# A change to a kernel

A Trainium2 kernel in raw Bass. Each change is traced through the code before it is run; then its result is given, and at the end why.

## The inputs

From the reference program:

~~~python
D_MODEL = 1024
BATCH = 1
SEQ = 2048
DEPTH = 1
CHUNK = 64
CONV_WIDTH = 3
D_CONV = D_MODEL
HEAD_DIM = 64
N_HEADS = D_MODEL // HEAD_DIM
D_RWKV = N_HEADS * HEAD_DIM
DECAY_RANK = 64
AAA_RANK = 64
VMIX_RANK = 32
GATE_RANK = 128
N_EXPERTS = 32
N_GROUPS = 8
EXPERTS_PER_GROUP = N_EXPERTS // N_GROUPS
TOP_K = 2
D_EXPERT = 512
M_BLK = 128
NORM_EPS = 1e-6
LN_X_EPS = 64e-5
N_PLAIN = 3 * D_CONV + 2 * D_MODEL
N_SHIFT = 3 * D_RWKV + DECAY_RANK + AAA_RANK + GATE_RANK
N_IN = N_PLAIN + N_SHIFT
kernel_name = 'hybrid_conv_rwkv7_grouped_moe_trunk'
_drawn_inputs = setup_inputs
def setup_inputs(seed: int = 0) -> dict:
    key = jax.random.key(seed)
    ks = jax.random.split(key, 32)
    f32 = jnp.float32
    nrm = lambda k, shape, scale: jax.random.normal(k, shape, f32) * scale
    inv = lambda n: float(n) ** -0.5
    return {
        'x': nrm(ks[0], (BATCH, SEQ, D_MODEL), 1.0),
        'c': nrm(ks[1], (BATCH, D_MODEL), 1.0),
        'w_ada': nrm(ks[2], (DEPTH, D_MODEL, 6 * D_MODEL), 0.5 * inv(D_MODEL)),
        'b_ada': nrm(ks[3], (DEPTH, 6 * D_MODEL), 0.01),
        'norm1_gain': 1.0 + nrm(ks[4], (DEPTH, D_MODEL), 0.05),
        'norm2_gain': 1.0 + nrm(ks[5], (DEPTH, D_MODEL), 0.05),
        'w_in': nrm(ks[6], (DEPTH, D_MODEL, N_IN), inv(D_MODEL)),
        'token_mu': jax.random.uniform(ks[7], (DEPTH, N_SHIFT), f32),
        'conv_w': nrm(ks[8], (DEPTH, CONV_WIDTH, D_CONV), inv(CONV_WIDTH)),
        'w0': jnp.linspace(-6.0, -1.0, D_RWKV, dtype=f32)[None, :] + nrm(ks[9], (DEPTH, D_RWKV), 0.1),
        'decay_up': nrm(ks[10], (DEPTH, DECAY_RANK, D_RWKV), 0.1 * inv(DECAY_RANK)),
        'a0': nrm(ks[11], (DEPTH, D_RWKV), 0.1),
        'aaa_up': nrm(ks[12], (DEPTH, AAA_RANK, D_RWKV), 0.5 * inv(AAA_RANK)),
        'gate_up': nrm(ks[13], (DEPTH, GATE_RANK, D_RWKV), inv(GATE_RANK)),
        'k_k': 0.85 + nrm(ks[14], (DEPTH, D_RWKV), 0.05),
        'k_a': 1.0 + nrm(ks[15], (DEPTH, D_RWKV), 0.05),
        'r_k': nrm(ks[16], (DEPTH, N_HEADS, HEAD_DIM), 0.1),
        'ln_x_w': 1.0 + nrm(ks[17], (DEPTH, D_RWKV), 0.05),
        'ln_x_b': nrm(ks[18], (DEPTH, D_RWKV), 0.01),
        'vmix_down': nrm(ks[19], (DEPTH - 1, D_MODEL, VMIX_RANK), inv(D_MODEL)),
        'vmix_up': nrm(ks[20], (DEPTH - 1, VMIX_RANK, D_RWKV), inv(VMIX_RANK)),
        'v0': nrm(ks[21], (DEPTH - 1, D_RWKV), 0.1),
        'w_out': nrm(ks[22], (DEPTH, D_MODEL, D_MODEL), inv(D_MODEL)),
        'w_router': nrm(ks[23], (D_MODEL, N_EXPERTS), inv(D_MODEL)),
        'router_bias': nrm(ks[24], (N_EXPERTS,), 0.01),
        'w_expert_in': nrm(ks[25], (DEPTH, N_EXPERTS, D_MODEL, 2 * D_EXPERT), inv(D_MODEL)),
        'w_expert_out': nrm(ks[26], (DEPTH, N_EXPERTS, D_EXPERT, D_MODEL), inv(D_EXPERT)),
        'final_gain': 1.0 + nrm(ks[27], (D_MODEL,), 0.05),
    }
def setup_inputs(seed=0):
    import zlib
    import numpy as np
    out = dict(_drawn_inputs(seed))
    spreads = {}
    factors = {'decay_up': 8.0,
     'a0': 4.535,
     'k_k': 4.097,
     'k_a': 3.375,
     'ln_x_w': 3.959,
     'ln_x_b': 34.188}
    for name, (base, spread) in spreads.items():
        noise = np.random.default_rng([zlib.crc32(name.encode()), seed]).standard_normal(out[name].shape)
        drawn = base * np.exp(spread * noise) if base else spread * noise
        out[name] = __import__('jax').numpy.asarray(drawn.astype(out[name].dtype))
    for name, factor in factors.items():
        out[name] = (out[name] * factor).astype(out[name].dtype)
    return out
~~~

## The kernel

This version passes the check below. Parts that the changes do not touch are left out, as marked.

~~~python
import math
from contextlib import ExitStack
import concourse.bass as bass
from concourse import mybir
F32 = mybir.dt.float32
I32 = mybir.dt.int32
U32 = mybir.dt.uint32
ALU = mybir.AluOpType
ACT = mybir.ActivationFunctionType
AX = mybir.AxisListType
ds = bass.ds
P = 128
D = 1024
KT = D // P
T = 2048
G = 512
NG = T // G
C = 64
NC = G // C
STEPS = KT * NG
NTILE = T // P
HD = 64
NE = 32
NGRP = 8
EPG = NE // NGRP
DE = 512
NB = 64
# ... lines 28 to 55 left out
NUSE = len(PLAN)
ON_ACT = [u for u in PLAN if u[0] == "TR"]
ON_DVE = [u for u in PLAN if u[0] != "TR"]
def build(nc, io, out):
    ctx = ExitStack()
    with ctx:
        names = """consts_ready c_sig cond_ready par_rows par_T par_ready ada_done ada_row ada_T mod_ready xn_ready rw_in
        parq_step rank_done rank_carry rank_scaled rank_mixed rank_out rank_saved cleared ups_in gate_in wa_in gd_in
        par_step zdec_done zaaa_done sgT_done cum_done norm_done center_done var_done gup_done bonus_done
        proj_done sg_ready a_ready carry_saved sgT_copied ksq_ready norm_max rk_ready rkbd_ready kk_ready
# ... lines 66 to 72 stand in the diff
        ada_trip""".split()
        S = {n: ctx.enter_context(nc.semaphore(n)) for n in names}
        by_slot = "ada_w x_in mT_in x5_in x1_out xn2_out we_in xg_in y_out y8_in x8_in o_out".split()
        SL = {n: [ctx.enter_context(nc.semaphore(f"{n}{s}")) for s in range(2)] for n in by_slot}
        w_in_sem = [ctx.enter_context(nc.semaphore(f"w_{n}_in")) for n, _ in COLS]
        def sb(stack, name, shape, dt=F32):
            return stack.enter_context(nc.sbuf_tensor(name, shape, dt))
        def dram(name, shape, dt=F32):
            return nc.dram_tensor(name, shape, dt, kind="Internal").ap()
        rank_s = dram("rank_s", [2, P, T])
        merged_s = dram("merged_s", [D, T])
# ... lines 84 to 90 stand in the diff
        M0, M1 = banks[2], banks[3]
        SA, SB, SC, SD = banks[4], banks[5], banks[6], banks[7]
        RING = [SD, SA, SB, SC]
        ident = sb(ctx, "ident", [P, P])
        ones_bd = sb(ctx, "ones_bd", [P, P])
        center = sb(ctx, "center", [P, P])
        tri = sb(ctx, "tri", [P, P])
        mN = sb(ctx, "mN", [P, 192])
        m0n = sb(ctx, "m0n", [P, P])
        m0Tn = sb(ctx, "m0Tn", [P, P])
        mlev = sb(ctx, "mlev", [P, 5, P])
        PT = sb(ctx, "PT", [P, NQ, KT])
        PT2 = sb(ctx, "PT2", [P, 18])
        om2 = sb(ctx, "om2", [P, 2])
        adaT = sb(ctx, "adaT", [P, 48])
        modc = sb(ctx, "modc", [P, 4, KT])
        epsc = sb(ctx, "epsc", [P, 4])
        nz = sb(ctx, "nz", [P, NG])
        main = ctx.enter_context(ExitStack())
        p1 = ExitStack()
# ... lines 111 to 113 left out
        csig = sb(p1, "csig", [P, KT])
        cond = sb(p1, "cond", [P, KT])
        adaw = sb(p1, "adaw", [P, 2, KT, 512])
        adarow = sb(p1, "adarow", [1, 48 * P])
        ada48 = sb(p1, "ada48", [48, P])
        iop = sb(p1, "iop", [P, P], I32)
        iof = sb(p1, "iof", [P, P], I32)
# ... lines 121 to 127 left out
        p1.close()
        hT = sb(main, "hT", [P, KT, T])
        p2 = ExitStack()
# ... lines 131 to 133 left out
        p3 = ExitStack()
        wrank = sb(p3, "wrank", [P, KT, 256])
# ... lines 136 to 138 left out
        p3.close()
        p2.close()
        p4 = ExitStack()
        w = sb(p4, "w", [P, 8, KT, P])
# ... lines 143 to 179 left out
        St = sb(p4, "St", [P, 2, P])
        pcs = sb(p4, "pcs", [P, NC])
        p4.close()
        main.close()
        rk = sg
        yc, rs = yT, sq
        sgT = Pinv
        rn = cg
        g1b = sb(ctx, "g1b", [P, D])
        g2b = sb(ctx, "g2b", [P, D])
# ... lines 190 to 195 stand in the diff
        x5 = sb(p5, "x5", [P, 2, D])
        x1t = sb(p5, "x1t", [P, 2, D])
        xn2 = sb(p5, "xn2", [P, 2, D])
        sq5 = sb(p5, "sq5", [P, D])
        st5 = sb(p5, "st5", [P, 2, 4])
        h2T = sb(p5, "h2T", [P, 2, KT, P])
        wr = sb(p5, "wr", [P, KT, NE])
# ... lines 203 to 233 stand in the diff
        xT = sb(p7, "xT", [P, 2, KT, P])
        gsig = sb(p7, "gsig", [P, 2, DE])
        actb = sb(p7, "actb", [P, 2, DE])
# ... lines 237 to 242 stand in the diff
        x8 = sb(p8, "x8", [P, 2, D])
        c8 = sb(p8, "c8", [P, 2, D])
        o8 = sb(p8, "o8", [P, 2, D])
        sq8 = sb(p8, "sq8", [P, D])
        st8 = sb(p8, "st8", [P, 2, 4])
        dix = sb(p8, "dix", [P, 2, 2], U32)
        wdx = sb(p8, "wdx", [P, 2, 2])
        p8.close()
        block = ctx.enter_context(nc.Block())
# ... lines 252 to 261 left out
        e_in = io["w_expert_in"]
        e_out = io["w_expert_out"]
# ... lines 264 to 289 left out
        def _(sp):
# ... lines 291 to 302 left out
            for n in range(12):
                if n >= 2:
                    sp.wait_ge(S["ada_done"], n - 1)
                sp.dma_start(adaw[:, n % 2], w_ada[:, :, 512 * n:512 * n + 512]).then_inc(SL["ada_w"][n % 2], 16)
# ... lines 307 to 313 left out
            def load_x(n, s):
                if not last_pair_free(n):
                    sp.wait_ge(S["tr_done"], (n - 2) * 2 + 2)
                sp.dma_start(xt[:, s], x_rows[ds(n * P, P), :]).then_inc(SL["x_in"][s], 16)
# ... lines 318 to 327 left out
            def load_col(j, ct):
                sp.dma_start(w[:, j], w_cols[:, :, ds(ct * P + COLS[j][1], P)]).then_inc(w_in_sem[j], 16)
            def load_ups(ct):
                sp.dma_start(UP[0:64, 0, :], io["decay_up"][0, :, ds(ct * P, P)]).then_inc(S["ups_in"], 16)
                sp.dma_start(UP[64:128, 1, :], io["aaa_up"][0, :, ds(ct * P, P)]).then_inc(S["ups_in"], 16)
            def load_gate(ct):
                sp.dma_start(UP[:, 2, :], io["gate_up"][0, :, ds(ct * P, P)]).then_inc(S["gate_in"], 16)
# ... lines 335 to 341 left out
            def load_step(ct, g, final=False):
# ... lines 343 to 354 left out
                if not first(i):
                    sp.wait_ge(S["merged_ready"], i)
                    pct, pg = (ct, g - 1) if g else (ct - 1, NG - 1)
                    sp.dma_start(merged_s[ds(pct * P, P), pg * G:pg * G + G], mg[:, :]).then_inc(S["merged_out"], 16)
# ... lines 359 to 369 left out
            with sp.Fori(1, KT - 1) as ct:
                for g in range(NG):
                    load_step(ct, g)
            for g in range(NG):
                load_step(KT - 1, g, final=g == NG - 1)
            sp.wait_ge(S["merged_ready"], STEPS)
            sp.dma_start(merged_s[(KT - 1) * P:, (NG - 1) * G:], mg[:, :]).then_inc(S["merged_out"], 16)
            sp.wait_ge(S["merged_out"], 16 * STEPS)
# ... lines 378 to 383 left out
            sp.dma_start(brow5[0:1, 3 * D:3 * D + NE], io["router_bias"].rearrange("(o n) -> o n", o=1))\
                .then_inc(S["bcast_rows"], 16)
            mview = merged_s.rearrange("(k p) t -> p k t", p=P)
            def load5(n, s):
# ... lines 388 to 390 left out
                sp.dma_start(mT[:, s], mview[:, :, ds(n * P, P)]).then_inc(SL["mT_in"][s], 16)
                sp.dma_start(x5[:, s], x_rows[ds(n * P, P), :]).then_inc(SL["x5_in"][s], 16)
            def store5(n, s):
                sp.wait_ge(S["x1_ready"], n + 1)
                sp.dma_start(x1_s[ds(n * P, P), :], x1t[:, s]).then_inc(SL["x1_out"][s], 16)
                sp.wait_ge(S["xn2_ready"], n + 1)
                sp.dma_start(xn2_s[ds(n * P, P), :], xn2[:, s]).then_inc(SL["xn2_out"][s], 16)
            load5(0, 0)
            load5(1, 1)
            with sp.Fori(1, NTILE // 2) as h:
                for s in range(2):
                    store5(h * 2 + s - 2, s)
# ... lines 403 to 413 stand in the diff
                    sp.wait_ge(S["y2_done"], n - 1)
                e = sp.value_load(blk[0:1, ds(n, 1)], min_val=0, max_val=NE - 1)
                sp.dma_start(WI[:, s], e_in[0, ds(e, 1), :, :].rearrange("e (k p) n -> p (e k) n", p=P))\
                    .then_inc(SL["we_in"][s], 16)
                sp.dma_start(WO[:, s], e_out[0, ds(e, 1), :, :].rearrange("e (k p) n -> p (e k) n", p=P))\
                    .then_inc(SL["we_in"][s], 16)
            def store_y(n, s):
# ... lines 421 to 428 stand in the diff
                    store_y(h * 2 + s - 2, s)
            for s in range(2):
                store_y(NB - 2 + s, s)
            def load8(n, s):
                if not (isinstance(n, int) and n < 2):
                    sp.wait_ge(S["x2_ready"], n - 1)
                sp.dma_start(x8[:, s], x1_s[ds(n * P, P), :]).then_inc(SL["x8_in"][s], 16)
            def store8(n, s):
                sp.wait_ge(S["o_ready"], n + 1)
                sp.dma_start(out_rows[ds(n * P, P), :], o8[:, s]).then_inc(SL["o_out"][s], 16)
            for s in range(2):
                sp.wait_ge(SL["y_out"][s], 16 * NB // 2)
# ... lines 441 to 448 left out
            for s in range(2):
                sp.wait_ge(SL["o_out"][s], 16 * NTILE // 2)
        @block.gpsimd
        def _(pool):
            nc.gpsimd.memset(ident[:, :], 0.0).then_inc(S["patterns"], 1)
            nc.gpsimd.memset(low[:, :], 1.0).then_inc(S["patterns"], 1)
            nc.gpsimd.memset(upp[:, :], 1.0).then_inc(S["patterns"], 1)
            nc.gpsimd.iota(iop[:, :], pattern=[[0, P]], base=0, channel_multiplier=1).then_inc(S["patterns"], 1)
            nc.gpsimd.iota(iof[:, :], pattern=[[1, P]], base=0, channel_multiplier=0).then_inc(S["patterns"], 1)
            pool.wait_ge(S["patterns"], 5)
            nc.gpsimd.affine_select(out=ident[:, :], in_=ident[:, :], compare_op=ALU.not_equal, fill=1.0, base=0,
                                    pattern=[[-1, P]], channel_multiplier=1).then_inc(S["patterns"], 1)
            nc.gpsimd.affine_select(out=low[:, :], in_=low[:, :], compare_op=ALU.is_gt, fill=0.0, base=0,
# ... lines 462 to 476 stand in the diff
                           allow_small_or_imprecise_dtypes=True).then_inc(S["patterns"], 1)
            nc.gpsimd.memset(sut[:, :], 1.0).then_inc(S["patterns"], 1)
            nc.gpsimd.memset(onesq[:, :], 1.0).then_inc(S["patterns"], 1)
            pool.wait_ge(S["patterns"], 15)
# ... lines 481 to 491 stand in the diff
            for s in range(2):
                pool.wait_ge(SL["xn2_out"][s], 16 * NTILE // 2)
            def gather(n, s):
                if not (isinstance(n, int) and n < 2):
                    pool.wait_ge(SL["xg_in"][s], (n // 2) * 16)
                    pool.wait_ge(S["tr_done"], 4 * NTILE + (n - 1) * 2)
                nc.gpsimd.tensor_copy(idxs[:, s:s + 1], IDX[:, ds(n, 1)]).then_inc(S["index_col"], 1)
                pool.wait_ge(S["index_col"], n + 1)
                nc.gpsimd.tensor_tensor(gate[:, 0:1], gate[:, 1:2], gate[:, 1:2], ALU.add)
                pool.indirect_dma_start(out=xg[:, s], out_offset=None, in_=xn2_s,
                                        in_offset=bass.IndirectOffsetOnAxis(idxs[:, s:s + 1], 0))\
                    .then_inc(SL["xg_in"][s], 16)
            gather(0, 0)
            gather(1, 1)
            with pool.Fori(1, NB // 2) as h:
                for s in range(2):
                    gather(h * 2 + s, s)
            for s in range(2):
                pool.wait_ge(SL["y_out"][s], 16 * NB // 2)
            def gather8(n, s):
                if not (isinstance(n, int) and n < 2):
                    pool.wait_ge(S["y12"], n - 1)
                    pool.wait_ge(S["index_col"], NB + n - 1)
                nc.gpsimd.tensor_copy(dix[:, s, :], dest[:, :, ds(n, 1)].rearrange("p a b -> p (a b)"))\
                    .then_inc(S["index_col"], 1)
                pool.wait_ge(S["index_col"], NB + n + 1)
                nc.gpsimd.tensor_tensor(gate[:, 0:1], gate[:, 1:2], gate[:, 1:2], ALU.add)
                pool.indirect_dma_start(out=ya[:, s], out_offset=None, in_=y_s,
                                        in_offset=bass.IndirectOffsetOnAxis(dix[:, s, 0:1], 0))\
                    .then_inc(SL["y8_in"][s], 16)
                pool.indirect_dma_start(out=yb[:, s], out_offset=None, in_=y_s,
                                        in_offset=bass.IndirectOffsetOnAxis(dix[:, s, 1:2], 0))\
                    .then_inc(SL["y8_in"][s], 16)
# ... lines 525 to 530 left out
        def _(pe):
            mm, tr = nc.tensor.matmul, nc.tensor.transpose
            pe.wait_ge(S["patterns"], 6)
            pe.wait_ge(S["par_rows"], 16 * 18)
            tr(PJ[0][:, 0:112], rows1[:, :], ident[0:112, 0:112])
            tr(PJ[1][:, 0:18], rows2[:, :], ident[0:18, 0:18]).then_inc(S["par_T"], 1)
            pe.wait_ge(S["cond_ready"], 1)
            for n in range(12):
                pe.wait_ge(SL["ada_w"][n % 2], 16 * (n // 2 + 1))
# ... lines 540 to 542 left out
                for k in range(KT):
                    ins = mm(bk[0:1, :], cond[:, k:k + 1], adaw[:, n % 2, k, :], start=k == 0, stop=k == KT - 1)
                ins.then_inc(S["ada_done"], 1)
            pe.wait_ge(S["ada_trip"], 32)
            tr(SA[:, 0:48], ada48[:, :], ident[0:48, 0:48]).then_inc(S["ada_T"], 1)
            def transpose_x(n, s):
# ... lines 549 to 551 left out
                for k in range(4):
                    ins = tr(PJ[0][:, k * P:k * P + P], xt[:, s, k * P:k * P + P], ident[:, :])
# ... lines 554 to 556 left out
                for k in range(4, 8):
                    ins = tr(PJ[1][:, (k - 4) * P:(k - 3) * P], xt[:, s, k * P:k * P + P], ident[:, :])
# ... lines 559 to 563 left out
            for g in range(NG):
                for m in range(2):
                    if g:
                        pe.wait_ge(S["rank_mixed"], 2 * (g - 1) + m + 1)
                    for k in range(KT):
                        ins = mm((M0, M1)[m][:, :], wrank[:, k, m * P:m * P + P], hT[:, k, g * G:g * G + G],
                                 start=k == 0, stop=k == KT - 1)
# ... lines 571 to 573 left out
            def zdec(i):
# ... lines 575 to 578 left out
                mm(M0[:, :], UP[:, 0, :], WAc[:, :], start=True, stop=True).then_inc(S["zdec_done"], 1)
            def zaaa(i):
                if not first(i):
                    pe.wait_ge(S["branch"], i * 3 - 1)
                mm(M1[:, :], UP[:, 1, :], WAc[:, :], start=True, stop=True).then_inc(S["zaaa_done"], 1)
            def sg_transposes(i):
                pe.wait_ge(S["sg_ready"], i + 1)
                for j in range(4):
                    ins = tr(M0[:, j * P:j * P + P], sg[:, j * P:j * P + P], ident[:, :])
                ins.then_inc(S["sgT_done"], 1)
            def cum(i):
                pe.wait_ge(S["sgT_copied"], i + 1)
                pe.wait_ge(S["a_ready"], i + 1)
                for j in range(4):
                    ins = mm(M1[:, j * P:j * P + P], sgT[:, j * P:j * P + P], tri[:, :], start=True, stop=True)
                ins.then_inc(S["cum_done"], 1)
            def norm(i):
                pe.wait_ge(S["ksq_ready"], i + 1)
                mm(M0[:, :], ones_bd[:, :], sq[:, :], start=True, stop=True).then_inc(S["norm_done"], 1)
            def gup(i):
# ... lines 599 to 604 left out
                mm(M1[:, :], UP[:, 2, :], GDc[:, :], start=True, stop=True).then_inc(S["gup_done"], 1)
            def bonus(i):
# ... lines 607 to 612 left out
                mm(M0[:, :], rkbd[:, :], rk[:, :], start=True, stop=True).then_inc(S["bonus_done"], 1)
            def centred(q):
                pe.wait_ge(S["yT_copied"], q + 1)
                mm(M1[:, :], center[:, :], yT[:, :], start=True, stop=True).then_inc(S["center_done"], 1)
            def variance(q):
                pe.wait_ge(S["yc_step"], q * 2 + 2)
                mm(M0[:, :], ones_bd[:, :], sq[:, :], start=True, stop=True).then_inc(S["var_done"], 1)
# ... lines 620 to 624 left out
            def proj(i, j, between):
# ... lines 626 to 630 left out
                for k in range(KT):
                    ins = mm(PJ[j % 2][:, :], w[:, j, k, :], hT[:, k, ds(group(i) * G, G)],
                             start=k == 0, stop=k == KT - 1)
                    if k == KT - 1:
# ... lines 635 to 637 left out
            def seq_x(q, c):
# ... lines 639 to 646 left out
                mm(SA[:, 0:P], GKb[:, c, 64:192], tok[:, 0, c, :], start=True, stop=False)
                mm(SA[:, 0:P], AR[:, c, 64:192], St[:, c % 2, :], start=False, stop=True).then_inc(S["x_done"], 1)
            def seq_u(q, c):
                pe.wait_ge(S["x_copied"], q * NC + c + 1)
                mm(SA[:, 0:P], Qm[:, c, :], xs[:, :], start=True, stop=True).then_inc(S["u_done"], 1)
            def seq_sy(q, c):
# ... lines 653 to 655 left out
                mm(SB[:, 0:P], tok[:, 2, c, :], tok[:, 0, c, :], start=True, stop=False)
                mm(SB[:, 0:P], tok[:, 1, c, :], ut[:, :], start=False, stop=True).then_inc(S["s_done"], 1)
                n = 128 if c < NC - 1 else 64
                y = SC[:, c * C:c * C + n]
                mm(y, tok[:, 0, c, :], GKb[:, c, 0:n], start=True, stop=False)
                mm(y, ut[:, :], LTb[:, c, 0:n], start=False, stop=False)
                mm(y, St[:, c % 2, :], AR[:, c, 0:n], start=False, stop=True).then_inc(S["y_done"], 1)
# ... lines 663 to 675 left out
            def grams(i):
                pe.wait_ge(S["operands"], i * 5 + 4)
                for n, u in enumerate(PLAN):
# ... lines 679 to 690 left out
                    if kind == "L":
                        for c in range(4 * b, 4 * b + 4):
                            ins = mm(bk[:, (c % 4) * P:(c % 4) * P + P], AR[:, c, 64:192], Bb[:, c, :],
                                     start=True, stop=True)
                    elif kind in ("LT", "GK"):
                        if u == ("GK", 0, 0, 0):
                            pe.wait_ge(S["operands"], i * 5 + 5)
                        for z in range(2):
                            c = 4 * b + 2 * h + z
                            ins = mm(bk[:, z * 192:z * 192 + 192], (Bb if kind == "LT" else Kb)[:, c, :],
                                     AR[:, c, :], start=True, stop=True)
                    elif kind == "TR":
                        if b == 0:
                            pe.wait_ge((S["V_written"], S["hats"], S["hats"])[lv], (i + 1, i * 2 + 1, i * 2 + 2)[lv])
                        for c in range(4 * b, 4 * b + 4):
                            ins = tr(bk[:, (c % 4) * P:(c % 4) * P + P], (Vb, Bb, Kb)[lv][:, c, :], ident[:, :])
                    else:
# ... lines 708 to 712 left out
                        for c in range(4 * b, 4 * b + 4):
                            ins = mm(bk[:, (c % 4) * P:(c % 4) * P + P],
# ... lines 715 to 740 left out
            with pe.Fori(1, STEPS) as i:
                step(i, i - 1)
            for c in range(NC):
                seq_x(STEPS - 1, c)
                seq_u(STEPS - 1, c)
                seq_sy(STEPS - 1, c)
            pe.wait_ge(S["branch"], STEPS * 3 - 1)
            centred(STEPS - 1)
            pe.wait_ge(S["branch"], STEPS * 3)
            variance(STEPS - 1)
            pe.wait_ge(S["bcast_rows"], 64)
            pe.wait_ge(S["cleared"], 9)
            pe.wait_ge(S["yc_step"], STEPS * 2)
            pe.wait_ge(S["rs_step"], STEPS * 2 - 1)
            for n in range(7):
                wd = 512 if n < 6 else NE
                if n >= 2:
                    pe.wait_ge(S["bcast_ready"], n - 1)
                mm(PJ[n % 2][:, 0:wd], ones_row[0:1, :], brow5[0:1, 512 * n:512 * n + wd], start=True, stop=True)\
# ... lines 760 to 762 left out
            def out_product(n, s):
                pe.wait_ge(SL["mT_in"][s], uses(n) * 16)
                if not (isinstance(n, int) and n < 2):
                    pe.wait_ge(S["mixed"], n - 1)
                for j in range(2):
                    for k in range(KT):
                        ins = mm(banks[2 * s + j][:, :], mT[:, s, k, :], wo[:, k, j * 512:j * 512 + 512],
                                 start=k == 0, stop=k == KT - 1)
                ins.then_inc(S["mix_done"], 1)
            def router(n, s):
                pe.wait_ge(S["xn2_ready"], n + 1)
                for half in range(2):
                    if not first(n):
                        pe.wait_ge((S["T_act"], S["T_dve"])[half], NTILE + n)
                    for k in range(4):
                        kk_ = 4 * half + k
                        ins = tr((SA, SB)[half][:, k * P:k * P + P], xn2[:, s, kk_ * P:kk_ * P + P], ident[:, :])
# ... lines 780 to 782 left out
                if not first(n):
                    pe.wait_ge(S["logit_copied"], n)
                for k in range(KT):
                    ins = mm(SC[:, 0:NE], h2T[:, s, k, :], wr[:, k, :], start=k == 0, stop=k == KT - 1)
                ins.then_inc(S["logit_done"], 1)
            out_product(0, 0)
            out_product(1, 1)
            router(0, 0)
            with pe.Fori(1, NTILE // 2) as h:
                out_product(h * 2, 0)
                router(h * 2 - 1, 1)
                out_product(h * 2 + 1, 1)
                router(h * 2, 0)
            router(NTILE - 1, 1)
            pe.wait_ge(S["rank_mm"], 1)
# ... lines 798 to 805 stand in the diff
                pe.wait_ge(SL["xg_in"][s], uses(n) * 16)
                for half in range(2):
                    if not first(n):
                        pe.wait_ge((S["T_act"], S["T_dve"])[half], 2 * NTILE + n)
                    for k in range(4):
                        kk_ = 4 * half + k
                        ins = tr(TX[half][:, k * P:k * P + P], xg[:, s, kk_ * P:kk_ * P + P], ident[:, :])
                    ins.then_inc(S["tr_done"], 1)
            def gate_up(n, s):
                pe.wait_ge(SL["we_in"][s], uses(n) * 32)
# ... lines 816 to 819 left out
                for j in range(2):
                    for k in range(KT):
                        ins = mm(GU[j][:, :], xT[:, s, k, :], WI[:, s, k, j * DE:j * DE + DE],
                                 start=k == 0, stop=k == KT - 1)
                ins.then_inc(S["gu_done"], 1)
            def act_T(n, s):
# ... lines 826 to 828 left out
                for k in range(4):
                    ins = tr(TA[:, k * P:k * P + P], actb[:, s, k * P:k * P + P], ident[:, :])
                ins.then_inc(S["actT_done"], 1)
            def down(n, s):
# ... lines 833 to 836 left out
                for j in range(2):
                    for k in range(DE // P):
                        ins = mm(Y2[j][:, :], aT[:, s, k * P:k * P + P], WO[:, s, k, j * 512:j * 512 + 512],
                                 start=k == 0, stop=k == DE // P - 1)
# ... lines 841 to 847 left out
            with pe.Fori(1, NB // 2) as h:
# ... lines 849 to 854 left out
            act_T(NB - 1, 1)
            down(NB - 1, 1)
        @block.scalar
        def _(act):
# ... lines 859 to 862 left out
            def norm_x(n, s):
                act.wait_ge(SL["x_in"][s], uses(n) * 16)
# ... lines 865 to 871 left out
            def evac_x(n):
                act.wait_ge(S["tr_done"], n * 2 + 1)
                for k in range(4):
                    ins = fn(hT[:, k, ds(n * P, P)], PJ[0][:, k * P:k * P + P], ACT.Identity,
# ... lines 876 to 925 left out
            def step(i, q):
# ... lines 927 to 935 left out
                fn(T3[:, :, 0:1], T3[:, :, G:G + 1], ACT.Copy, scale=nz[:, ds(group(i), 1)]).then_inc(S["carry_saved"], 1)
# ... lines 937 to 1004 left out
            with act.Fori(1, STEPS) as i:
                step(i, i - 1)
            for c in range(NC):
                seq(STEPS - 1, c)
            copy_y(STEPS - 1)
            act.wait_ge(S["post_step"], STEPS * 4 - 7)
            centre(STEPS - 1)
            rstd(STEPS - 1)
# ... lines 1013 to 1021 left out
            def evac5(n, s):
# ... lines 1023 to 1028 left out
                fn(aff[:, ds(n * NE, NE)], SC[:, 0:NE], ACT.Copy).then_inc(S["logit_copied"], 1)
# ... lines 1030 to 1037 left out
            act.wait_ge(S["logit_copied"], NTILE)
            fn(aff[:, :], aff[:, :], ACT.Sigmoid).then_inc(S["aff_ready"], 1)
# ... lines 1040 to 1050 left out
            def y_half(n, s):
                act.wait_ge(S["y2_done"], n + 1)
                if not (isinstance(n, int) and n < 2):
                    act.wait_ge(SL["y_out"][s], (n // 2) * 16)
# ... lines 1055 to 1060 left out
            act.wait_ge(S["idx_ready"], 1)
# ... lines 1062 to 1067 left out
            with act.Fori(1, NB // 2) as h:
# ... lines 1069 to 1074 left out
            actT(NB - 1, 1)
            y_half(NB - 1, 1)
            def tile8(n, s):
                act.wait_ge(SL["y8_in"][s], uses(n) * 32)
# ... lines 1079 to 1081 left out
                fn(c8[:, s], ya[:, s], ACT.Copy, scale=wts[:, 0, ds(n, 1)]).then_inc(S["y1w"], 1)
# ... lines 1083 to 1090 left out
            for s in range(2):
                act.wait_ge(SL["y_out"][s], 16 * NB // 2)
            pairs(act, tile8)
        @block.vector
        def _(dve):
            V = nc.vector
            links = [0]
            def link(ins):
                links[0] += 1
                ins.then_inc(S["chain"], 1)
                dve.wait_ge(S["chain"], links[0])
# ... lines 1102 to 1106 left out
            dve.wait_ge(S["patterns"], 5)
            dve.wait_ge(S["patterns"], 8)
# ... lines 1109 to 1112 left out
            for lv in range(7):
                link(V.tensor_scalar(geq[:, lv, :], lx[:, :], float(2 ** lv), None, ALU.is_ge))
# ... lines 1115 to 1198 left out
            def post(q):
# ... lines 1200 to 1210 left out
                if not first(q):
                    dve.wait_ge(S["merged_out"], q * 16)
# ... lines 1213 to 1217 left out
            def start_seq(q):
                if not first(q):
                    dve.wait_ge(S["S_updated"], q * NC)
                V.tensor_scalar(St[:, 0, :], St[:, 0, :], nz[:, ds(group(q), 1)], None, ALU.mult)\
                    .then_inc(S["S_init"], 1)
                dve.wait_ge(S["S_init"], q + 1)
            def step(i, q):
# ... lines 1225 to 1229 left out
                V.tensor_copy(par[:, :], PT[:, :, ds(i // NG, 1)].rearrange("p a b -> p (a b)"))\
# ... lines 1231 to 1293 left out
                V.tensor_scalar(ub[:, 0:2], ub[:, G:G + 2], nz[:, ds(group(i), 1)], None, ALU.mult)\
# ... lines 1295 to 1321 left out
                for u in ON_DVE:
# ... lines 1323 to 1326 left out
                    def over(m, n=4):
                        return m.unsqueeze(1).to_broadcast([P, n, m.shape[1]])
# ... lines 1329 to 1342 left out
                    if kind == "L":
                        wait_evac(dve, i, u)
                        V.tensor_tensor(Tm[:, cs, :], Tm[:, cs, :], over(ident[:, :]), ALU.add)\
                            .then_inc(S["T_seeded"], 1)
                    if kind == "LT" and h == 1:
# ... lines 1348 to 1351 left out
                        V.tensor_tensor(Qm[:, cs, :], Qm[:, cs, :], over(ident[:, :]), ALU.add)\
                            .then_inc(S["Q_seeded"], 1)
                    if u == ("Q", 1, 1, 0):
                        dve.wait_ge(S["operands"], i * 5 + 2)
                        dve.wait_ge(S["operands"], i * 5 + 4)
                        V.tensor_tensor(Bb[:, :, :], Bb[:, :, :],
                                        pcs[:, :].unsqueeze(2).to_broadcast([P, NC, P]), ALU.mult)\
                            .then_inc(S["hats"], 1)
                    if u == ("Q", 2, 1, 0):
                        dve.wait_ge(S["operands"], i * 5 + 5)
                        V.tensor_tensor(Kb[:, :, :], Kb[:, :, :],
                                        pcs[:, :].unsqueeze(2).to_broadcast([P, NC, P]), ALU.mult)\
                            .then_inc(S["hats"], 1)
            step(0, None)
            with dve.Fori(1, STEPS) as i:
                step(i, i - 1)
            link(V.tensor_copy(parQ[:, :], par[:, :]))
            start_seq(STEPS - 1)
            for c in range(NC):
                S_update(STEPS - 1, c)
            dve.wait_ge(S["branch"], STEPS * 3 - 2)
            dve.wait_ge(S["branch"], STEPS * 3 - 1)
            dve.wait_ge(S["branch"], STEPS * 3)
            post(STEPS - 1)
            V.memset(ones_row[0:1, :], 1.0).then_inc(S["cleared"], 1)
            for n in range(7):
                dve.wait_ge(S["bcast_done"], n + 1)
                dst = [g1b, g1b, g2b, g2b, fgb, fgb, biasb][n]
                wd, at_ = (512, 512 * (n % 2)) if n < 6 else (NE, 0)
                V.tensor_copy(dst[:, at_:at_ + wd], PJ[n % 2][:, 0:wd]).then_inc(S["bcast_ready"], 1)
            dve.wait_ge(S["bcast_ready"], 7)
            def residual(n, s):
                dve.wait_ge(S["mix_done"], n + 1)
                if not (isinstance(n, int) and n < 2):
                    dve.wait_ge(SL["x1_out"][s], (n // 2) * 16)
# ... lines 1387 to 1393 left out
                dve.wait_ge(SL["x5_in"][s], uses(n) * 16)
                V.tensor_tensor(x1t[:, s], x1t[:, s], x5[:, s], ALU.add).then_inc(S["x1_ready"], 1)
            def scale5(n, s):
                dve.wait_ge(S["rstd"], NTILE + n + 1)
                if not (isinstance(n, int) and n < 2):
                    dve.wait_ge(S["tr_done"], 2 * NTILE + (n - 1) * 2)
                    dve.wait_ge(SL["xn2_out"][s], (n // 2) * 16)
# ... lines 1401 to 1418 left out
            dve.wait_ge(S["aff_ready"], 1)
            dve.wait_ge(S["patterns"], 16)
            for s in range(2):
                dve.wait_ge(SL["xn2_out"][s], 16 * NTILE // 2)
                dve.wait_ge(SL["x1_out"][s], 16 * NTILE // 2)
            TT, TS, RED = V.tensor_tensor, V.tensor_scalar, V.tensor_reduce
            (sel, masked, eq, oh1, oh2, tmp, both, rank, tot, posn) = lg
            def e3(t):
                return t[:, :].rearrange("p (n e) -> p n e", e=NE)
            def g3(t):
                return t[:, :].rearrange("p (n g) -> p n g", g=NGRP)
            def pick(t, m):
                return t[:, :].rearrange("p (x m) -> p x m", m=EPG)[:, :, m]
            def bc(t, k):
                return t.unsqueeze(2).to_broadcast([P, t.shape[1], k])
            link(TT(e3(sel), e3(aff), biasb[:, :].unsqueeze(1).to_broadcast([P, NTILE, NE]), ALU.add))
            for d, a, b, op in ((0, 0, 1, ALU.max), (1, 0, 1, ALU.min), (2, 2, 3, ALU.max), (3, 2, 3, ALU.min)):
                link(TT(s8[d][:, :], pick(sel, a), pick(sel, b), op))
            link(TT(s8[4][:, :], s8[0][:, :], s8[2][:, :], ALU.max))
            link(TT(s8[5][:, :], s8[0][:, :], s8[2][:, :], ALU.min))
            link(TT(s8[6][:, :], s8[1][:, :], s8[3][:, :], ALU.max))
            link(TT(s8[5][:, :], s8[5][:, :], s8[6][:, :], ALU.max))
            link(TT(s8[4][:, :], s8[4][:, :], s8[5][:, :], ALU.add))
            link(RED(s16[0][:, :], g3(s8[4]), AX.X, ALU.max))
            link(TT(g3(s8[5]), g3(s8[4]), bc(s16[0][:, :], NGRP), ALU.is_equal))
            link(TT(s8[5][:, :], s8[5][:, :], revg[:, :], ALU.mult))
            link(RED(s16[0][:, :], g3(s8[5]), AX.X, ALU.max))
            link(TT(g3(s8[6]), g3(s8[5]), bc(s16[0][:, :], NGRP), ALU.is_equal))
            link(TS(s8[7][:, :], s8[6][:, :], 3e38, -3e38, ALU.mult, ALU.add))
            grp = sel[:, :].rearrange("p (x m) -> p x m", m=EPG)
            msk = masked[:, :].rearrange("p (x m) -> p x m", m=EPG)
            link(TT(msk, grp, bc(s8[6][:, :], EPG), ALU.mult))
            link(TT(msk, msk, bc(s8[7][:, :], EPG), ALU.add))
            for j, oh in ((0, oh1), (1, oh2)):
                link(RED(s16[1][:, :], e3(masked), AX.X, ALU.max))
                link(TT(e3(eq), e3(masked), bc(s16[1][:, :], NE), ALU.is_equal))
                link(TT(eq[:, :], eq[:, :], reve[:, :], ALU.mult))
                link(RED(s16[1][:, :], e3(eq), AX.X, ALU.max))
                link(TT(e3(oh), e3(eq), bc(s16[1][:, :], NE), ALU.is_equal))
                link(TT(tmp[:, :], oh[:, :], aff[:, :], ALU.mult))
                link(RED(s16[2 + j][:, :], e3(tmp), AX.X, ALU.add))
                if j == 0:
                    link(TS(tmp[:, :], oh[:, :], -3e38, None, ALU.mult))
                    link(TT(masked[:, :], masked[:, :], tmp[:, :], ALU.add))
            link(TT(s16[4][:, :], s16[2][:, :], s16[3][:, :], ALU.add))
            link(V.reciprocal(s16[5][:, :], s16[4][:, :]))
            link(TT(wts[:, 0, :], s16[2][:, :], s16[5][:, :], ALU.mult))
            link(TT(wts[:, 1, :], s16[3][:, :], s16[5][:, :], ALU.mult))
            TT(both[:, :], oh1[:, :], oh2[:, :], ALU.add).then_inc(S["rank_mm"], 1)
            dve.wait_ge(S["rank_mm"], 2)
            link(V.tensor_copy(rank[:, :], PJ[0][:, :]))
            link(V.tensor_copy(tot[:, :], PJ[1][:, :]))
            for n in range(1, NTILE):
                link(TT(tot[:, n * NE:n * NE + NE], tot[:, n * NE:n * NE + NE], tot[:, n * NE - NE:n * NE], ALU.add))
            link(TT(rank[:, NE:], rank[:, NE:], tot[:, 0:RW - NE], ALU.add))
            size = tot[:, RW - NE:]
            link(TS(e32[0][:, 0:NE], size, float(P - 1), None, ALU.add))
            link(V.tensor_copy(e32i[:, :], e32[0][:, 0:NE]))
            link(TS(e32i[:, :], e32i[:, :], 7, None, ALU.arith_shift_right))
            link(V.memset(e32[1][:, 0:32], 0.0))
            link(V.tensor_copy(e32[1][:, 32:64], e32i[:, :]))
            link(V.memset(e32[2][:, 0:32], 0.0))
            src, dst = e32[1], e32[2]
# ... lines 1482 to 1487 stand in the diff
                link(TT(tmp[:, :], posn[:, :], oh[:, :], ALU.mult))
# ... lines 1489 to 1500 stand in the diff
                if not (isinstance(n, int) and n < 2):
                    dve.wait_ge(S["gu_done"], n - 1)
                for k in range(4):
                    ins = V.tensor_scalar(xT[:, s, 4 + k, :], banks[5][:, k * P:k * P + P],
                                          modc[:, 2, 4 + k:5 + k], modc[:, 3, 4 + k:5 + k], ALU.mult, ALU.add)
                ins.then_inc(S["T_dve"], 1)
            def swiglu(n, s):
                dve.wait_ge(S["sig_ready"], n + 1)
                V.tensor_tensor(gsig[:, s], banks[0][:, :], gsig[:, s], ALU.mult).then_inc(S["silu_ready"], 1)
                dve.wait_ge(S["silu_ready"], n + 1)
# ... lines 1511 to 1513 left out
            def y_half(n, s):
                dve.wait_ge(S["y2_done"], n + 1)
                if not (isinstance(n, int) and n < 2):
                    dve.wait_ge(SL["y_out"][s], (n // 2) * 16)
# ... lines 1518 to 1523 left out
            with dve.Fori(1, NB // 2) as h:
# ... lines 1525 to 1529 left out
            y_half(NB - 1, 1)
            for s in range(2):
                dve.wait_ge(SL["y_out"][s], 16 * NB // 2)
            def tile8(n, s):
                dve.wait_ge(S["y1w"], n + 1)
                V.scalar_tensor_tensor(out=c8[:, s], in0=yb[:, s], scalar=wts[:, 1, ds(n, 1)], in1=c8[:, s],
# ... lines 1536 to 1539 left out
                dve.wait_ge(SL["x8_in"][s], uses(n) * 16)
                V.tensor_tensor(c8[:, s], c8[:, s], x8[:, s], ALU.add).then_inc(S["x2_ready"], 1)
            def out8(n, s):
                dve.wait_ge(S["rstd"], 2 * NTILE + n + 1)
                if not (isinstance(n, int) and n < 2):
                    dve.wait_ge(SL["o_out"][s], (n // 2) * 16)
# ... lines 1546 to 1558 left out
def kernel(**inputs):
# ... lines 1560 to 1565 left out
    for name in _INS:
        a = _np.ascontiguousarray(inputs[name])
        arrays[f"in_{name}_dram"] = a
        io[name] = nc.dram_tensor(f"in_{name}_dram", a.shape, _mybir.dt.from_np(a.dtype), kind="ExternalInput").ap()
# ... lines 1570 to 1573 left out
~~~

## The check

Each version is built for the chip and then run in the instruction-level simulator with its race detector on. The run must end, and the outputs must be finite and agree with the reference within bounds. A version can fail by a data race, a semaphore race, a deadlock, NaN or inf, wrong values, a read of memory that it has not written, or a refusal by the build. The simulator fills memory that was never written with NaN and refuses most reads of bytes that still belong to an earlier tile.

## Change 1, to the kernel above

~~~diff
--- before.py
+++ after.py
@@ -66,7 +66,7 @@
         b_ready V_written ch_copied u_carry u_made cb_gated x_done u_done s_done y_done x_copied u_copied
         S_updated S_init yT_copied merged_ready merged_out gram_done gram_evac T_seeded Q_half Q_seeded
         tok_copied wo_in bcast_rows bcast_done bcast_ready mix_done mixed x1_ready xn2_ready logit_done
-        logit_copied aff_ready rank_mm tbl_out tbl_back tbl_T idx_ready dest_ready scat_out blk_ready
+        logit_copied aff_ready rank_mm hot_ready idx_mm idx_ready dest_ready blk_ready
         gu_done sig_ready silu_ready act_ready actT_done actT_ready y2_done y_act y_dve y1w y12 y12g
         x2_ready o_ready shift_scaled shifted operands gates branch km_step rn_step P_step hats rs_step
         yc_step post_step conv_step sumsq ln_done rstd tr_done T_act T_dve index_col chain patterns
@@ -84,7 +84,6 @@
         x1_s = dram("x1_s", [T, D])
         xn2_s = dram("xn2_s", [T, D])
         ada_s = dram("ada_s", [48, P])
-        tbl_s = dram("tbl_s", [NB * P, 1])
         y_s = dram("y_s", [NB * P, D])
         banks = [ctx.enter_context(nc.psum_tensor(f"bank{i}", [P, 512], F32)) for i in range(8)]
         PJ = banks[0:2]
@@ -190,6 +189,20 @@
         fgb = sb(ctx, "fgb", [P, D])
         biasb = sb(ctx, "biasb", [P, NE])
         aff = sb(ctx, "aff", [P, NTILE * NE])
+        dest = sb(ctx, "dest", [P, 2, NTILE], U32)
+        wts = sb(ctx, "wts", [P, 2, NTILE])
+        gate = sb(ctx, "gate", [P, 2])
+        IDX = sb(ctx, "IDX", [P, NB], U32)
+        blk = sb(ctx, "blk", [1, NB], I32)
+        pc = ExitStack()
+        RW = NTILE * NE
+        revg = sb(pc, "revg", [P, NTILE * NGRP])
+        reve = sb(pc, "reve", [P, RW])
+        sut = sb(pc, "sut", [P, P])
+        onesq = sb(pc, "onesq", [P, P])
+        tid = sb(pc, "tid", [P, NTILE])
+        lane = sb(pc, "lane", [P, P])
+        bidx = sb(pc, "bidx", [1, NB, NE])
         p5 = ExitStack()
         wo = sb(p5, "wo", [P, KT, D])
         mT = sb(p5, "mT", [P, 2, KT, P])
@@ -203,31 +216,23 @@
         ones_row = sb(p5, "ones_row", [1, P])
         brow5 = sb(p5, "brow5", [1, 3 * D + NE])
         p5.close()
-        dest = sb(ctx, "dest", [P, 2, NTILE], U32)
-        wts = sb(ctx, "wts", [P, 2, NTILE])
-        gate = sb(ctx, "gate", [P, 2])
-        IDX = sb(ctx, "IDX", [P, NB], U32)
-        blk = sb(ctx, "blk", [1, NB], I32)
+        p7 = ExitStack()
+        WI = sb(p7, "WI", [P, 2, KT, 2 * DE])
         p6 = ExitStack()
-        RW = NTILE * NE
         lg = [sb(p6, f"lg{i}", [P, RW]) for i in range(10)]
         s8 = [sb(p6, f"s8_{i}", [P, NTILE * NGRP]) for i in range(8)]
         s16 = [sb(p6, f"s16_{i}", [P, NTILE]) for i in range(6)]
         e32 = [sb(p6, f"e32_{i}", [P, 64]) for i in range(6)]
         e32i = sb(p6, "e32i", [P, NE], I32)
-        revg = sb(p6, "revg", [P, NTILE * NGRP])
-        reve = sb(p6, "reve", [P, RW])
-        sut = sb(p6, "sut", [P, P])
-        onesq = sb(p6, "onesq", [P, P])
-        tid = sb(p6, "tid", [P, NTILE])
-        tblz = sb(p6, "tblz", [NB, P])
-        tblr = sb(p6, "tblr", [NB, P])
-        bidx = sb(p6, "bidx", [1, NB, NE])
         bcmp = sb(p6, "bcmp", [1, NB, NE])
         bf = sb(p6, "bf", [1, NB])
+        hiI = sb(p6, "hiI", [P, 2, NTILE], U32)
+        loI = sb(p6, "loI", [P, 2, NTILE], U32)
+        hiF = sb(p6, "hiF", [P, 2, NTILE])
+        loF = sb(p6, "loF", [P, 2, NTILE])
+        hotP = [sb(p6, f"hotP{j}", [P, NTILE, P]) for j in range(2)]
+        hotB = [sb(p6, f"hotB{j}", [P, NTILE, NB]) for j in range(2)]
         p6.close()
-        p7 = ExitStack()
-        WI = sb(p7, "WI", [P, 2, KT, 2 * DE])
         WO = sb(p7, "WO", [P, 2, DE // P, D])
         xg = sb(p7, "xg", [P, 2, D])
         idxs = sb(p7, "idxs", [P, 2], U32)
@@ -237,6 +242,7 @@
         aT = sb(p7, "aT", [P, 2, DE])
         ysb = sb(p7, "ysb", [P, 2, D])
         p7.close()
+        pc.close()
         p8 = ExitStack()
         ya = sb(p8, "ya", [P, 2, D])
         yb = sb(p8, "yb", [P, 2, D])
@@ -403,11 +409,6 @@
                     load5(h * 2 + s, s)
             for s in range(2):
                 store5(NTILE - 2 + s, s)
-            sp.wait_ge(S["patterns"], 11)
-            sp.dma_start(tbl_s.rearrange("(b p) o -> b (p o)", p=P), tblz[:, :]).then_inc(S["tbl_out"], 16)
-            sp.wait_ge(S["scat_out"], 16 * 2 * NTILE)
-            sp.dma_start(tblr[:, :], tbl_s.rearrange("(b p) o -> b (p o)", p=P)).then_inc(S["tbl_back"], 16)
-            sp.wait_ge(S["idx_ready"], 1)
             sp.wait_ge(S["blk_ready"], 1)
             def load_expert(n, s):
                 if not (isinstance(n, int) and n < 2):
@@ -421,8 +422,15 @@
                 sp.wait_ge(S["y_act"], n + 1)
                 sp.wait_ge(S["y_dve"], n + 1)
                 sp.dma_start(y_s[ds(n * P, P), :], ysb[:, s]).then_inc(SL["y_out"][s], 16)
-            load_expert(0, 0)
-            load_expert(1, 1)
+            for n in range(2):
+                e = sp.value_load(blk[0:1, n:n + 1], min_val=0, max_val=NE - 1)
+                sp.dma_start(WI[:, n], e_in[0, ds(e, 1), :, :].rearrange("e (k p) n -> p (e k) n", p=P))\
+                    .then_inc(SL["we_in"][n], 16)
+            sp.wait_ge(S["idx_ready"], 1)
+            for n in range(2):
+                e = sp.value_load(blk[0:1, n:n + 1], min_val=0, max_val=NE - 1)
+                sp.dma_start(WO[:, n], e_out[0, ds(e, 1), :, :].rearrange("e (k p) n -> p (e k) n", p=P))\
+                    .then_inc(SL["we_in"][n], 16)
             with sp.Fori(1, NB // 2) as h:
                 for s in range(2):
                     load_expert(h * 2 + s, s)
@@ -462,15 +470,13 @@
                                     pattern=[[-1, P]], channel_multiplier=1).then_inc(S["patterns"], 1)
             nc.gpsimd.affine_select(out=upp[:, :], in_=upp[:, :], compare_op=ALU.is_gt, fill=0.0, base=0,
                                     pattern=[[1, P]], channel_multiplier=-1).then_inc(S["patterns"], 1)
-            for s in range(2):
-                pool.wait_ge(SL["xn2_out"][s], 16 * NTILE // 2)
-                pool.wait_ge(SL["x1_out"][s], 16 * NTILE // 2)
-            pool.wait_ge(S["logit_copied"], NTILE)
+            pool.wait_ge(S["merged_out"], 16 * STEPS)
             nc.gpsimd.iota(revg[:, :].rearrange("p (n g) -> p n g", g=NGRP), pattern=[[0, NTILE], [-1, NGRP]],
                            base=NGRP, channel_multiplier=0, allow_small_or_imprecise_dtypes=True).then_inc(S["patterns"], 1)
             nc.gpsimd.iota(reve[:, :].rearrange("p (n e) -> p n e", e=NE), pattern=[[0, NTILE], [-1, NE]],
                            base=NE, channel_multiplier=0, allow_small_or_imprecise_dtypes=True).then_inc(S["patterns"], 1)
-            nc.gpsimd.memset(tblz[:, :], 0.0).then_inc(S["patterns"], 1)
+            nc.gpsimd.iota(lane[:, :], pattern=[[1, P]], base=0, channel_multiplier=0,
+                           allow_small_or_imprecise_dtypes=True).then_inc(S["patterns"], 1)
             nc.gpsimd.iota(tid[:, :], pattern=[[P, NTILE]], base=0, channel_multiplier=1,
                            allow_small_or_imprecise_dtypes=True).then_inc(S["patterns"], 1)
             nc.gpsimd.iota(bidx[0:1, :, :], pattern=[[1, NB], [0, NE]], base=0, channel_multiplier=0,
@@ -481,11 +487,6 @@
             nc.gpsimd.affine_select(out=sut[:, :], in_=sut[:, :], compare_op=ALU.is_gt, fill=0.0, base=0,
                                     pattern=[[1, P]], channel_multiplier=-1).then_inc(S["patterns"], 1)
             pool.wait_ge(S["dest_ready"], 1)
-            pool.wait_ge(S["tbl_out"], 16)
-            for n in range(NTILE):
-                for j in range(2):
-                    pool.indirect_dma_start(out=tbl_s, out_offset=bass.IndirectOffsetOnAxis(dest[:, j, n:n + 1], 0),
-                                            in_=tid[:, n:n + 1], in_offset=None).then_inc(S["scat_out"], 16)
             nc.gpsimd.memset(gate[:, :], 0.0).then_inc(S["patterns"], 1)
             pool.wait_ge(S["patterns"], 17)
             pool.wait_ge(S["idx_ready"], 1)
@@ -798,8 +799,12 @@
             pe.wait_ge(S["patterns"], 16)
             mm(PJ[0][:, :], sut[:, :], lg[6][:, :], start=True, stop=True)
             mm(PJ[1][:, :], onesq[:, :], lg[6][:, :], start=True, stop=True).then_inc(S["rank_mm"], 1)
-            pe.wait_ge(S["tbl_back"], 16)
-            tr(SD[:, 0:NB], tblr[:, :], ident[0:NB, 0:NB]).then_inc(S["tbl_T"], 1)
+            for j in range(2):
+                pe.wait_ge(S["hot_ready"], j + 1)
+                for n in range(NTILE):
+                    ins = mm(SD[:, 0:NB], hotP[j][:, n, :], hotB[j][:, n, :], start=j == 0 and n == 0,
+                             stop=j == 1 and n == NTILE - 1)
+            ins.then_inc(S["idx_mm"], 1)
             pe.wait_ge(S["idx_ready"], 1)
             GU, Y2, TX, TA = banks[0:2], banks[2:4], banks[4:6], banks[6]
             def rows_T(n, s):
@@ -1482,6 +1487,11 @@
             for sh in (1, 2, 4, 8, 16):
                 link(TT(dst[:, 32:64], src[:, 32:64], src[:, 32 - sh:64 - sh], ALU.add))
                 src, dst = dst, src
+            link(TT(bcmp[0:1, :, :], bidx[0:1, :, :], src[0:1, 32:64].unsqueeze(1).to_broadcast([1, NB, NE]),
+                     ALU.is_ge))
+            link(RED(bf[0:1, :], bcmp[0:1, :, :], AX.X, ALU.add))
+            link(TS(bf[0:1, :], bf[0:1, :], float(NE - 1), None, ALU.min))
+            V.tensor_copy(blk[0:1, :], bf[0:1, :]).then_inc(S["blk_ready"], 1)
             link(TS(e32[3][:, 0:NE], src[:, 31:63], float(P), None, ALU.mult))
             link(TT(e3(posn), e3(rank), e32[3][:, 0:NE].unsqueeze(1).to_broadcast([P, NTILE, NE]), ALU.add))
             for j, oh in ((0, oh1), (1, oh2)):
@@ -1489,12 +1499,17 @@
                 link(RED(s16[j][:, :], e3(tmp), AX.X, ALU.add))
                 link(V.tensor_copy(dest[:, j, :], s16[j][:, :]))
             V.tensor_copy(e32[4][0:1, 0:1], s16[0][0:1, 0:1]).then_inc(S["dest_ready"], 1)
-            link(TT(bcmp[0:1, :, :], bidx[0:1, :, :], src[0:1, 32:64].unsqueeze(1).to_broadcast([1, NB, NE]),
-                     ALU.is_ge))
-            link(RED(bf[0:1, :], bcmp[0:1, :, :], AX.X, ALU.add))
-            link(TS(bf[0:1, :], bf[0:1, :], float(NE - 1), None, ALU.min))
-            V.tensor_copy(blk[0:1, :], bf[0:1, :]).then_inc(S["blk_ready"], 1)
-            dve.wait_ge(S["tbl_T"], 1)
+            link(TS(hiI[:, :, :], dest[:, :, :], 7, None, ALU.logical_shift_right))
+            link(TS(loI[:, :, :], dest[:, :, :], P - 1, None, ALU.bitwise_and))
+            link(V.tensor_copy(hiF[:, :, :], hiI[:, :, :]))
+            link(V.tensor_copy(loF[:, :, :], loI[:, :, :]))
+            for j in range(2):
+                TT(hotP[j][:, :, :], lane[:, :].unsqueeze(1).to_broadcast([P, NTILE, P]), bc(loF[:, j, :], P),
+                   ALU.is_equal)
+                link(TT(hotB[j][:, :, :], lane[:, 0:NB].unsqueeze(1).to_broadcast([P, NTILE, NB]),
+                        bc(hiF[:, j, :], NB), ALU.is_equal))
+                TT(hotB[j][:, :, :], hotB[j][:, :, :], bc(tid[:, :], NB), ALU.mult).then_inc(S["hot_ready"], 1)
+            dve.wait_ge(S["idx_mm"], 1)
             V.tensor_copy(IDX[:, :], SD[:, 0:NB]).then_inc(S["idx_ready"], 1)
             def xT_half(n, s):
                 dve.wait_ge(S["tr_done"], 4 * NTILE + n * 2 + 2)
~~~

### Trace

1. Hunks in order.
- Names: `tbl_out tbl_back tbl_T scat_out` go; `hot_ready idx_mm` come.
- DRAM: `tbl_s` goes.
- SBUF: `dest wts gate IDX blk` are allocated earlier. A new stack `pc` (`revg reve sut onesq tid lane bidx`) lies under p5, p7 and p6. `WI` is allocated before p6, and `WO` onward takes p6's place. New in p6: `hiI loI hiF loF hotP hotB`. `pc` closes before p8.
- SP: table store and read-back go. `WI` for n=0,1 loads after `blk_ready`, `WO` after `idx_ready`.
- Pool: patterns 9 to 16 start after `merged_out`; `lane` replaces `tblz`; scatters go.
- PE: 32 matmuls into `SD[:, 0:NB]` replace the transpose.
- DVE: the `blk` computation moves up; one-hot building is added; the wait becomes `idx_mm`.

2. Space. `pc`: 512+2048+512+512+64+512+8192 = 12352 bytes. `WI`: 2\*8\*1024\*4 = 65536. p6: lg 20480, s8 4096, s16 384, e32 1536, e32i 128, bcmp 8192, bf 256, the four small ones 512, hotP 16384, hotB 8192, total 60160. The rest of p7: 32768+8192+8+8192+4096\*3+8192 = 69640. The peak of these stacks is 12352+65536+69640 = 147528 above the permanent tensors, whose visible part is near 22.6 KB. That is far below the roughly 208 KiB the Trainium skill's SBUF page gives. The closes nest in LIFO order: p6 inside p7 inside pc.

3. Do the early pool writes hit live bytes? With stack placement, `g1b` begins where `hT` began. `g1b g2b fgb biasb aff` take 14464 bytes, the moved small tensors 776, and `pc` ends near 27.6 KB. `hT` is 65536, so `pc` lies wholly over `hT`. The pool waits `merged_out >= 16 * STEPS`. The last store follows `merged_ready` STEPS, given by `post(STEPS-1)`, which depends on projections of step STEPS-1, the last readers of `hT`. There are STEPS-1 stores in the steps plus the final one, so 16\*STEPS is reached, and only by completion of all of them. No live reader remains.

4. p5 moves up 13128 bytes. `wo` now covers about 27.6 to 60.4 KB, still over `hT`. `mT`, `x5` and so on come after SP's own `sp.wait_ge(S["merged_out"], 16 * STEPS)`. One write lacks that wait: `V.memset(ones_row[0:1, :], 1.0)` follows `post(STEPS - 1)` directly on DVE. Offset of `ones_row`: 27592+32768+8192\*4+4096+32+8192+1024 is about 106.5 KB. Before, it was about 93 KB, inside `w` (65.5 to 98.3 KB). Now it falls in p4 tensors after `w`. DVE, ACT and PE uses there are finished by `post`. The final DMA from `mg` may still be reading, so a race would need `mg` at that offset. Its declaration is in lines left out, so this stays an unproven risk.

5. Pattern counts. 8 initial; revg 9, reve 10, lane 11, tid 12, bidx 13, sut and onesq 15, `pool.wait_ge(15)`, affine_select 16, gate 17. DVE and PE wait 16, so `lane`, `tid`, `bidx` are written before any reader. The only printed wait for 11 was removed with `tblz`. One engine makes every increment.

6. `WI` early. It covers exactly wo 32768 + mT, x5, x1t, xn2 at 8192 each = 65536. SP waits `blk_ready`. DVE passed `aff_ready` and both `xn2_out` and `x1_out` totals first. `aff_ready` follows `logit_copied` NTILE, thus the last router and all products before it. So PE reads of `wo`, `mT`, `xn2` and the store reads have ended. p6 does not touch `WI`, so DVE may keep working there. lg0 over `sq5` and the next tensors over `h2T`, `wr` are ordered by the same `aff_ready`.

7. `WO` and `xg`. From p6's start, `WO` covers 0..32768: lg to most of bcmp. `xg` covers 32768..40960, touching bcmp's end, bf, hi/lo and the start of hotP. SP and pool both wait `idx_ready`, incremented after `idx_mm`, thus after the last matmul read of hotP/hotB and after DVE's reads. ACT's `act.wait_ge(S["idx_ready"], 1)` stands before its p7 work.

8. `we_in` counts. Slot 0 gets 16 for WI and 16 for WO; `gate_up(0)` waits 32. A partial mixture of the two DMAs cannot meet 32. Trip h=1 `load_expert(2, 0)` waits `y2_done >= 1`, then adds 32 to 64, and uses(2)=2 asks 64. The last, n=63, asks 32\*32. The four separate `value_load`s reread the same unchanged `blk`.

9. Is `src` right for the moved block? Five swaps starting from src=e32[1] leave src=e32[2], each addition linked. `bcmp`, `bf`, `bf` are linked, then `blk` carries `blk_ready`. Nothing later writes `blk` or `e32[2]`.

10. Shifts. `hiI` = dest >> 7 and `loI` = dest & 127 use U32 in and out with integer immediates. The DVE operands page says immediates are raw patterns in raw-bit mode, and the existing `arith_shift_right` uses the same form. Both results convert exactly to fp32. Both `dest[:, j, :]` copies are linked before.

11. One-hots. Is `hotP[0]` complete at `hot_ready` 1, having no increment itself? It precedes on DVE the linked `hotB` compare, and DVE is strict FIFO; the linked wait comes before the increment instruction is issued. The in-place multiply reads `hotB` after the link. For j=1 other buffers are written. Shapes: lane -> [P,16,128] against loF -> [P,16,128]; lane[:,0:64] against hiF -> [P,16,64]; all match.

12. Matmuls. lhsT [128,128], rhs [128,64], out [128,64], 256 bytes in bank 7. j=0,n=0 has start; the middle ones (j=0,n=8) add; j=1,n=15 has stop and `idx_mm`. No other group opens in that bank: routers use SA, SB, SC, ranks use PJ. out[l,b] = sum of (lo==l)(hi==b)\*tid. Example dest 300: hi 2, lo 44, so IDX[44,2] = token, the row of block 2. Slots are unique, so each sum has one nonzero term at most 2047 times 1. Padding gives 0, as the zeroed table did. The maximum of 4096+32\*127 = 8160 is below 8192, so hi <= 63. DVE reads SD only after `idx_mm`, so no collision.

13. Waiting cycle? PE waits `hot_ready` (DVE), DVE waits `idx_mm` (PE, after both), SP waits `blk_ready` then `idx_ready`, pool waits `dest_ready` then `idx_ready`. None feeds back: DVE needs nothing from SP or pool beyond patterns 16.

14. p8 lies over `pc` and `WI`. Its loaders wait all `y_out`, which follow every PE read of `WI`; `tid` and `lane` were last read before `idx_ready`. These bytes are free.

15. Weighing. No printed line shows a fault. The riskiest new access is `WI` loading over p5 while DVE still routes; `sp.wait_ge(S["blk_ready"], 1)`, behind `aff_ready` and the `xn2_out`/`x1_out` waits, closes it. The remaining doubt is `ones_row` moving onto an unseen p4 tensor while the last `mg` store is in flight; that would be a data race. The forecast is a pass.

Verdict before the run: it passes the check (chance of passing: 84 in 100).

### Result

The version passed the check. It also gave the right result on a Trainium2 chip.

## Why change 1 passed

A near version failed with a data race:

~~~text
RaceCondition: Single-core race (core 0)
WRITE(WI) without proper synchronization with prior op READ(lg7) which is DVE instruction #3220, but this WRITE is only synchronized with DVE instructions through #3218. The current op is SDMA packets on HWDGE queue of SP (qSPDynamicHW) engines 0,1,2,3,4,5,6,7,8,9,10,11,12,13,14,15 (#311 on engine 0).
Prior Instruction I-4438 : DVE TensorTensor wait:S[chain]>=107 out=[dt.float32@lg9_set:[[512, 128], [1, 512]]] in=[dt.float32@lg7_set:[[512, 128], [1, 512]], dt.float32@e32_3_set:[[64, 128], [0, 16], [1, 32]]] op=AluOpType.add  update:S[chain]++1
[cut]
~~~

From that version to this one:

~~~diff
--- before.py
+++ after.py
@@ -217,4 +217,6 @@
         brow5 = sb(p5, "brow5", [1, 3 * D + NE])
         p5.close()
+        p7 = ExitStack()
+        WI = sb(p7, "WI", [P, 2, KT, 2 * DE])
         p6 = ExitStack()
         lg = [sb(p6, f"lg{i}", [P, RW]) for i in range(10)]
@@ -232,7 +234,4 @@
         hotB = [sb(p6, f"hotB{j}", [P, NTILE, NB]) for j in range(2)]
         p6.close()
-        pc.close()
-        p7 = ExitStack()
-        WI = sb(p7, "WI", [P, 2, KT, 2 * DE])
         WO = sb(p7, "WO", [P, 2, DE // P, D])
         xg = sb(p7, "xg", [P, 2, D])
@@ -244,4 +243,5 @@
         ysb = sb(p7, "ysb", [P, 2, D])
         p7.close()
+        pc.close()
         p8 = ExitStack()
         ya = sb(p8, "ya", [P, 2, D])
@@ -423,6 +423,13 @@
                 sp.wait_ge(S["y_dve"], n + 1)
                 sp.dma_start(y_s[ds(n * P, P), :], ysb[:, s]).then_inc(SL["y_out"][s], 16)
-            load_expert(0, 0)
-            load_expert(1, 1)
+            for n in range(2):
+                e = sp.value_load(blk[0:1, n:n + 1], min_val=0, max_val=NE - 1)
+                sp.dma_start(WI[:, n], e_in[0, ds(e, 1), :, :].rearrange("e (k p) n -> p (e k) n", p=P))\
+                    .then_inc(SL["we_in"][n], 16)
+            sp.wait_ge(S["idx_ready"], 1)
+            for n in range(2):
+                e = sp.value_load(blk[0:1, n:n + 1], min_val=0, max_val=NE - 1)
+                sp.dma_start(WO[:, n], e_out[0, ds(e, 1), :, :].rearrange("e (k p) n -> p (e k) n", p=P))\
+                    .then_inc(SL["we_in"][n], 16)
             with sp.Fori(1, NB // 2) as h:
                 for s in range(2):
~~~

The easiest break is SP's `WI` load. It starts once `blk_ready` is up, while DVE still computes `posn`, `dest` and the one-hots. In the near version `pc` and `p6` both closed before `WI` was allocated, so `WI` lay over `pc` and over most of `p6`. The message shows it: `WRITE(WI)` is synchronized with DVE only through #3218, while #3220 reads lg7, which is `rank`, in the `TT(e3(posn), e3(rank), ...)` that follows the `blk` copy.

Now `WI` is allocated before `p6` and `pc.close()` comes after `p7.close()`. `WI`'s 65536 bytes lie above `pc` and cover exactly `wo`, `mT`, `x5`, `x1t` and `xn2`. Their users ended before `blk_ready`, because DVE first waited on `aff_ready` and on all `xn2_out` and `x1_out`.

`WO` does reuse `p6` bytes, so `sp.wait_ge(S["idx_ready"], 1)` holds it back until `idx_mm` and the `IDX` copy. The deciding rule comes from the code and the message: a DMA's write over reused bytes that another engine reads needs a wait on a semaphore increment that follows their last reader. `blk_ready` does not follow the readers in `p6`; `idx_ready` does. Each half alone was not run.

The trace in hindsight. The forecast was right. Step 6 decided it, with step 7 for `WO` and `xg`. Step 13 is false: "DVE needs nothing from SP or pool beyond patterns 16". After `patterns` 16 DVE also waits for all `xn2_out` and `x1_out`, which SP's stores increment. SP issues those stores before `sp.wait_ge(S["blk_ready"], 1)`, so there is still no cycle. The recounted totals stand: 12352, 60160, 69640, 147528 and 106.5 KB. Step 4 left open whether `ones_row` lands on `mg`, whose declaration is left out; the clean run reports no such race. Step 2's figure for the permanent tensors came from visible declarations.

To carry over. When a load is moved to an earlier semaphore, list every tensor whose bytes its destination reuses and check that the semaphore follows the last access of each, read or write; if only part of the load passes, split it and keep the rest behind the later wait.
